# A change to a kernel

A Trainium2 kernel in Tile for eight cores. Each change is traced through the code before it is run; then its result is given, and at the end why.

## The inputs

From the reference program:

~~~python
D_MODEL = 1024
BATCH = 1
SEQ = 256
DEPTH = 2
HEAD_DIM = 64
Q_BLOCK = 128
A_HEADS = 4
A_QK = A_HEADS * 2 * HEAD_DIM
A_V = A_HEADS * 2 * HEAD_DIM
B_HEADS = 8
B_W = B_HEADS * HEAD_DIM
GRID_W = 64
NA_ROWS_MAX = 8
NA_COLS = 16
C_HEADS = 8
C_W = C_HEADS * HEAD_DIM
C_CONFIGS = ((128, 1), (512, 4), (2048, 16))
T5_BUCKETS = 32
T5_MAX_DIST = 1024
T5_HEADS = A_HEADS + C_HEADS
D_FF = 2816
N_BRANCH = 3
IN_SPLITS = [A_QK, A_QK, A_V, B_W, B_W, B_W, C_W, C_W, C_W]
IN_COLS = sum(IN_SPLITS) + N_BRANCH * D_MODEL
EPS = 1e-6
kernel_name = "hybrid_gated_diff_na_dilated_encoder"
_drawn_inputs = setup_float32
def setup_float32(seed: int = 0) -> dict:
    key = jax.random.key(0)
    ks = jax.random.split(key, 26)
    nrm = lambda k, shape, s: jax.random.normal(k, shape, jnp.float32) * s
    gain = lambda k, shape: 1.0 + 0.05 * jax.random.normal(k, shape, jnp.float32)
    D = D_MODEL
    return {
        "x": nrm(ks[0], (BATCH, SEQ, D), 1.0),
        "g_ff1": gain(ks[1], (DEPTH, D)),
        "w1_ff1": nrm(ks[2], (DEPTH, D, D_FF), D ** -0.5),
        "w3_ff1": nrm(ks[3], (DEPTH, D, D_FF), D ** -0.5),
        "w2_ff1": nrm(ks[4], (DEPTH, D_FF, D), D_FF ** -0.5),
        "g_mix": gain(ks[5], (DEPTH, D)),
        "w_in": nrm(ks[6], (DEPTH, D, IN_COLS), D ** -0.5),
        "lam_q1": nrm(ks[7], (DEPTH, HEAD_DIM), 0.1),
        "lam_k1": nrm(ks[8], (DEPTH, HEAD_DIM), 0.1),
        "lam_q2": nrm(ks[9], (DEPTH, HEAD_DIM), 0.1),
        "lam_k2": nrm(ks[10], (DEPTH, HEAD_DIM), 0.1),
        "subln_g": gain(ks[11], (DEPTH, 2 * HEAD_DIM)),
        "na_rpb": nrm(ks[12], (DEPTH, B_HEADS, 2 * NA_ROWS_MAX - 1, 2 * NA_COLS - 1), 0.5),
        "t5_table": nrm(ks[13], (T5_BUCKETS, T5_HEADS), 0.5),
        "w_br_a": nrm(ks[14], (DEPTH, A_V, D), A_V ** -0.5),
        "w_br_b": nrm(ks[15], (DEPTH, B_W, D), B_W ** -0.5),
        "w_br_c": nrm(ks[16], (DEPTH, C_W, D), C_W ** -0.5),
        "w_o": nrm(ks[17], (DEPTH, D, D), D ** -0.5),
        "g_ff2": gain(ks[18], (DEPTH, D)),
        "w1_ff2": nrm(ks[19], (DEPTH, D, D_FF), D ** -0.5),
        "w3_ff2": nrm(ks[20], (DEPTH, D, D_FF), D ** -0.5),
        "w2_ff2": nrm(ks[21], (DEPTH, D_FF, D), D_FF ** -0.5),
        "g_final": gain(ks[22], (D,)),
    }
def setup_float32(seed=0):
    import zlib
    import numpy as np
    out = dict(_drawn_inputs(seed))
    spreads = {}
    factors = {'lam_q2': 5.341}
    for name, (base, spread) in spreads.items():
        noise = np.random.default_rng([zlib.crc32(name.encode()), seed]).standard_normal(out[name].shape)
        drawn = base * np.exp(spread * noise) if base else spread * noise
        out[name] = __import__('jax').numpy.asarray(drawn.astype(out[name].dtype))
    for name, factor in factors.items():
        out[name] = (out[name] * factor).astype(out[name].dtype)
    return out
def setup_inputs():
    return {k: jnp.asarray(v).astype(jnp.bfloat16) for k, v in setup_float32(0).items()}
~~~

## The kernel

This version passes the check below.

~~~python
import math
from contextlib import ExitStack
import ml_dtypes
import numpy as np
import concourse.bass as bass
from concourse import mybir
BF = mybir.dt.bfloat16
F32 = mybir.dt.float32
I32 = mybir.dt.int32
ALU = mybir.AluOpType
ACT = mybir.ActivationFunctionType
AX = mybir.AxisListType
GROUPS = [list(range(8))]
NEG = -1.0e30
EPS = 1e-6
MAGIC = 1597463007
C2, C1, C0 = (float(c) for c in np.polyfit(*(lambda t: (t, t ** -0.5))(1.0 + 0.0715 * np.cos((np.arange(64) + 0.5) * np.pi / 64)), 2))
CORES = ("core_a", "core_b", "hbm")
def input_shard_spec():
    cols = (None, None, CORES)
    return {
        "w1_ff1": cols, "w3_ff1": cols, "w2_ff1": (None, CORES, None),
        "w1_ff2": cols, "w3_ff2": cols,
        "w_o": cols, "w_br_a": cols, "w_br_b": cols, "w_br_c": cols,
        "g_mix": (None, CORES), "g_ff2": (None, CORES), "g_final": (CORES,),
    }
def t5_buckets(rel):
    rel = np.asarray(rel)
    n = np.abs(rel)
    nf = np.maximum(n, 1).astype(np.float32)
    large = 8 + (np.log(nf / np.float32(8)) / np.float32(math.log(1024 / 8)) * np.float32(8)).astype(np.int32)
    large = np.minimum(large, 15)
    return np.where(rel > 0, 16, 0) + np.where(n < 8, n, large)
def constants():
    parts, at = [], {}
    def put(name, a):
        full = np.zeros((128, a.shape[1]), np.float32)
        full[: a.shape[0]] = a
        at[name] = (sum(p.shape[1] for p in parts), a.shape[1])
        parts.append(full)
    eye = np.eye(128, dtype=np.float32)
    put("eye", eye)
    put("flip", eye[::-1])
    e64 = np.eye(64, dtype=np.float32)
    put("flip2", np.concatenate([e64[::-1], e64[::-1]], 1))
    put("eye2", np.concatenate([e64, e64], 0))
    c = 63 - np.arange(128) % 64
    start = np.clip(c - 8, 0, 48)
    kc = np.arange(64)
    ok = (kc[None] >= start[:, None]) & (kc[None] < start[:, None] + 16)
    put("keep", ok.astype(np.float32))
    put("drop", np.where(ok, 0.0, NEG).astype(np.float32))
    rel = np.arange(512) - 255
    mult = (np.abs(rel) <= 64) * 1 + (rel % 4 == 0) * 1 + (rel % 16 == 0) * 1
    logc = np.where(mult > 0, np.log(np.maximum(mult, 1)), NEG).astype(np.float32)
    hi = logc.astype(ml_dtypes.bfloat16).astype(np.float32)
    hot = (t5_buckets(rel)[None] == np.arange(32)[:, None]).astype(np.float32)
    hot = np.concatenate([hot, hi[None], (logc - hi)[None]], 0)
    return np.concatenate(parts, 1).astype(ml_dtypes.bfloat16), at, hot.astype(ml_dtypes.bfloat16)
def kernel(tc, ins, outs):
    nc = tc.nc
    out = outs[0]
    V, S, T = nc.vector, nc.scalar, nc.tensor
    table, at, hot_np = constants()
    table_d = nc.inline_tensor(table, name="ctab")
    hot_d = nc.inline_tensor(hot_np, name="chot")
    with ExitStack() as st:
        wp = st.enter_context(tc.sbuf_pool(name="weights", bufs=1))
        ap = st.enter_context(tc.sbuf_pool(name="acts", bufs=1))
        rp = st.enter_context(tc.sbuf_pool(name="rot", bufs=2))
        r1 = st.enter_context(tc.sbuf_pool(name="half", bufs=1))
        pm = st.enter_context(tc.psum_pool(name="pm", bufs=3))
        py = st.enter_context(tc.psum_pool(name="py", bufs=2))
        px = st.enter_context(tc.psum_pool(name="px", bufs=3))
        dp = st.enter_context(tc.tile_pool(name="dram", bufs=1, space=bass.MemoryType.DRAM))
        st.enter_context(tc.manual_schedule())
        pidv = nc.vector.partition_id()
        def bank(pool=pm, tag="mm"):
            return pool.tile([128, 512], F32, name=tag)
        grow = ap.tile([1, 1024], BF, name="grow")
        S.dma_start(out=grow[:], in_=ins["g_ff1"][0:1, :])
        ctab = ap.tile([128, table.shape[1]], BF, name="ctab")
        eye = ap.tile([128, 128], BF, name="eye")
        S.dma_start(out=eye[:], in_=table_d[:, 0:128])
        hot = ap.tile([34, 512], BF, name="hot")
        S.dma_start(out=hot[:], in_=hot_d[:, :])
        tab2 = ap.tile([34, 2], BF, name="tab2")
        V.memset(tab2[:, 0:1], 0.0)
        V.memset(tab2[:, 1:2], 1.0)
        x_nat = [r1.tile([128, 8, 128], BF, name=f"fo{t}")[:].rearrange("p k r -> p (k r)") for t in range(2)]
        def const(name, p=128):
            if name == "eye":
                return eye[0:p, :]
            o, n = at[name]
            return ctab[0:p, o:o + n]
        issued, queued, mm = [], [], [None]
        def load(dst, src):
            queued.append((dst, src))
        def pump(n, few=3, after=None):
            why = mybir.DependencyInfo(mybir.DependencyClass.Sync, mybir.DependencyReason.DATA)
            for _ in range(min(n, len(queued))):
                dst, src = queued.pop(0)
                i = nc.sync.dma_start(out=dst, in_=src)
                if few and len(issued) >= few:
                    tc.add_manual_dep(i.ins, issued[-few].ins.name, why, reason="few loads in flight")
                if after is not None:
                    tc.add_manual_dep(i.ins, after.ins.name, why, reason="the links are wanted before")
                    after = None
                issued.append(i)
        W = {}
        qa = ap.tile([128, 2, 128], BF, name="qa")
        qb = ap.tile([128, 2, 128], BF, name="qb")
        qc = ap.tile([128, 2, 128], BF, name="qc")
        vt = ap.tile([128, 2, 384], BF, name="vt")
        kt = ap.tile([128, 2, 256], BF, name="kt")
        wbc = [[wp.tile([128, 8, 128], BF, name=f"{z}{l}") for z in ("wb", "wc")] for l in range(2)]
        ones = ap.tile([128, 128], BF, name="ones")
        V.memset(ones[:], 1.0)
        for z in (qa[:], qb[:], qc[:], vt[:]):
            V.memset(z, 0.0)
        def load_ff(name, l, first=False):
            w1 = wp.tile([128, 8, 352], BF, name=f"w1_{name}{l}")
            w3 = wp.tile([128, 8, 352], BF, name=f"w3_{name}{l}")
            w2 = wp.tile([128, 3, 1024], BF, name=f"w2_{name}{l}")
            s1 = ins[f"w1_{name}"][l].rearrange("(k p) f -> p k f", p=128)
            s3 = ins[f"w3_{name}"][l].rearrange("(k p) f -> p k f", p=128)
            if first:
                load(x_nat[0], ins["x"][0, 0:128, :])
            for q in range(2):
                ks = slice(4 * q, 4 * q + 4)
                load(w1[:, ks, :], s1[:, ks, :])
                load(w3[:, ks, :], s3[:, ks, :])
            if first:
                load(x_nat[1], ins["x"][0, 128:256, :])
            if (name, l) == ("ff2", 1):
                s2 = ins["w2_ff2"][1, :, bass.ds(pid * 128, 128)].rearrange("(r q) d -> r q d", r=8)
                w2 = w2[:].rearrange("p c (r d) -> p c r d", r=8)
                for h in range(2):
                    rs = slice(4 * h, 4 * h + 4)
                    for c in range(2):
                        load(w2[:, c, rs, :], s2[rs, c:256:2, :].rearrange("r p d -> p r d"))
                load(w2[0:96, 2, :, :], s2[:, 256:352, :].rearrange("r p d -> p r d"))
            else:
                s2 = ins["w2_ff2"][l, bass.ds(pid * 352, 352), :] if name == "ff2" else ins["w2_ff1"][l]
                load(w2[:, 0:2, :], s2[0:256, :].rearrange("(p c) d -> p c d", p=128))
                load(w2[0:96, 2, :], s2[256:352, :])
            W[name, l] = (w1, w3, w2)
        def load_mix(l):
            w = wp.tile([128, 8, 1152], BF, name=f"win{l}")
            src = ins["w_in"][l].rearrange("(k p) c -> p k c", p=128)
            wv = w[:, :, 0:768].rearrange("p k (t c) -> p k t c", t=3)
            ha = pid // 2
            def halves(dst, s):
                for q in range(2):
                    load(dst[:, 4 * q:4 * q + 4], s[:, 4 * q:4 * q + 4])
            for t in (1, 0, 2):
                halves(wv[:, :, t, 0:128], src[:, :, bass.ds(ha * 128 + 512 * t, 128)])
                load(wv[:, :, t, 128:192], src[:, :, bass.ds(pid * 64 + 1536 + 512 * t, 64)])
                load(wv[:, :, t, 192:256], src[:, :, bass.ds(pid * 64 + 3072 + 512 * t, 64)])
            for n in range(3):
                halves(w[:, :, 768 + 128 * n:896 + 128 * n], src[:, :, bass.ds(pid * 128 + 4608 + 1024 * n, 128)])
            wa = wp.tile([128, 4, 128], BF, name=f"wa{l}")
            wb, wc = wbc[l]
            load(wb[0:64, :, :], ins["w_br_b"][l].rearrange("(h p) d -> p h d", p=64))
            load(wc[64:128, :, :], ins["w_br_c"][l].rearrange("(h p) d -> p h d", p=64))
            load(wa[:], ins["w_br_a"][l].rearrange("(h p) d -> p h d", p=128))
            wo = wp.tile([128, 8, 128], BF, name=f"wo{l}")
            halves(wo[:], ins["w_o"][l].rearrange("(r p) d -> p r d", p=128))
            W["mix", l] = (w, wa, wb, wc, wo)
        load_ff("ff1", 0, first=True)
        pump(8, 0)
        nc.sync.dma_start(out=ctab[:], in_=table_d[:, :])
        pid = nc.sync.partition_id()
        pidp = nc.gpsimd.partition_id()
        fhl = ap.tile([2, 2, 512], BF, name="fhl")
        fd = dp.tile([4, 512], BF, name="fd")
        x_own = ap.tile([128, 2, 128], BF, name="x_own")
        gown = ap.tile([128, 8], BF, name="gown")
        lam_in = ap.tile([128, 2, 4, 64], BF, name="lam_in")
        bias_b = ap.tile([128, 2, 2, 4, 64], BF, name="bias_b")
        bias_a = ap.tile([64, 2, 256], BF, name="bias_a")
        bias_c = ap.tile([128, 2, 2, 256], BF, name="bias_c")
        gfin = ap.tile([128, 128], BF, name="gfin")
        GI = {("mix", 0): 0, ("mix", 1): 1, ("ff2", 0): 2, ("ff2", 1): 3, ("ff1", 1): 4}
        small = nc.gpsimd.dma_start
        def own_loads():
            i = small(out=tab2[0:32, 0:1], in_=ins["t5_table"][:, bass.ds(pidp // 2, 1)])
            tc.add_manual_dep(i.ins, issued[3].ins.name, mybir.DependencyInfo(mybir.DependencyClass.Sync, mybir.DependencyReason.DATA), reason="the first weights go first")
            small(out=tab2[0:32, 1:2], in_=ins["t5_table"][:, bass.ds(pidp + 4, 1)])
            small(out=x_own[:], in_=ins["x"][0, :, bass.ds(pidp * 128, 128)].rearrange("(t p) d -> p t d", p=128))
            small(out=gown[:, 0:2], in_=ins["g_mix"][:, :].rearrange("l p -> p l"))
            small(out=gown[:, 4:5], in_=ins["g_ff1"][1, bass.ds(pidp * 128, 128)].unsqueeze(1))
            small(out=gown[:, 2:4], in_=ins["g_ff2"][:, :].rearrange("l p -> p l"))
            small(out=gown[:, 5:7], in_=ins["subln_g"][:, :].rearrange("l p -> p l"))
        def grid_bias_loads(half):
            rpb = ins["na_rpb"]
            for P in range(2):
                src = rpb[0].flatten()[bass.ds(pidp * 465 + (6 - 2 * half + P) * 31 - 48, 1)]
                for l in range(2):
                    small(out=bias_b[64 * P:64 * P + 64, l, half, :, :], in_=bass.AP(tensor=src.tensor, offset=src.offset + 3720 * l, ap=[[1, 64], [31, 4], [1, 64]]))
        def position_store():
            small(out=fd[:].rearrange("(a b) f -> a b f", a=2), in_=fhl[:])
        def bias_loads():
            src = fd[0:1, bass.ds((1 - pidp % 2) * 64, 256)]
            small(out=bias_a[:], in_=bass.AP(tensor=src.tensor, offset=src.offset, ap=[[1, 64], [128, 2], [1, 256]]))
            fda = fd[:]
            for b in range(2):
                small(out=bias_c[:, :, b, :], in_=bass.AP(tensor=fda.tensor, offset=fda.offset + (2 + b) * 512, ap=[[1, 128], [128, 2], [1, 256]]))
        def lambda_loads():
            for i, nm in enumerate(("lam_q1", "lam_k1", "lam_q2", "lam_k2")):
                small(out=lam_in[:, :, i, :], in_=ins[nm][:, :].partition_broadcast(128))
        def final_loads():
            nc.sync.dma_start(out=gfin[:], in_=ins["g_final"][:].partition_broadcast(128))
        def rsqrt_cols(v, rows=128):
            y = rp.tile([128, 1], F32, name="rs_y")[0:rows]
            t = rp.tile([128, 1], F32, name="rs_t")[0:rows]
            r = rp.tile([128, 1], F32, name="rs_r")[0:rows]
            V.tensor_scalar(y.bitcast(I32), v.bitcast(I32), -0.5, float(MAGIC), op0=ALU.mult, op1=ALU.add)
            V.tensor_scalar(t, y, v, y, op0=ALU.mult, op1=ALU.mult)
            V.tensor_scalar(r, t, C2, C1, op0=ALU.mult, op1=ALU.add)
            V.tensor_scalar(r, r, t, C0, op0=ALU.mult, op1=ALU.add)
            return y, r
        def mean_eps(total, n):
            v = rp.tile([128, 1], F32, name="rs_v")
            V.tensor_scalar(v[:], total, 1.0 / n, EPS, op0=ALU.mult, op1=ALU.add)
            return v[:]
        class Norm:
            pass
        def newton(nm, column=False):
            y, t = rsqrt_cols(nm.v)
            nm.dg = rp.tile([128, 128], BF, name="diag")
            V.tensor_scalar(nm.dg[:], const("eye"), y, t, op0=ALU.mult, op1=ALU.mult)
            if column:
                nm.rs = rp.tile([128, 1], F32, name="rs")
                V.tensor_tensor(nm.rs[:], y, t, op=ALU.mult)
        def spread(nm):
            bp = bank(px, "x")
            T.matmul(bp[:, 0:128], ones[:], nm.dg[:], start=True, stop=True)
            nm.bc = rp.tile([128, 128], F32, name="bc")
            S.copy(nm.bc[:], bp[:, 0:128])
        N = [Norm(), Norm()]
        gcol = ap.tile([128, 8], F32, name="gcol")
        junk = ap.tile([128, 1024], BF, name="junk")
        def first_gain():
            b = bank(px, "x")
            for k in range(8):
                T.matmul(b[:, k:k + 1], grow[0:1, 128 * k:128 * k + 128], ones[0:1, 0:1], start=k == 0, stop=k == 7)
            V.tensor_copy(gcol[:], b[:, 0:8])
        def zeros():
            for l in range(2):
                nc.gpsimd.memset(wbc[l][0][64:128, :, :], 0.0)
                nc.gpsimd.memset(wbc[l][1][0:64, :, :], 0.0)
        def first(t):
            h = rp.tile([128, 8, 128], BF, name=f"xall{t}")
            for q in range(2):
                b = bank(py, "y")
                for k in range(4):
                    T.matmul(b[:, 128 * k:128 * k + 128], x_nat[t][:, 512 * q + 128 * k:512 * q + 128 * k + 128], const("eye"), start=k == 0, stop=k == 3)
                if q:
                    for k in range(4):
                        S.activation(h[:, 4 + k, :], b[:, 128 * k:128 * k + 128], ACT.Copy, scale=gcol[:, 4 + k:5 + k])
                    continue
                V.tensor_tensor(h[:, 4 * q:4 * q + 4, :], b[:].rearrange("p (k r) -> p k r", k=4), gcol[:, 4 * q:4 * q + 4].unsqueeze(2).to_broadcast([128, 4, 128]), op=ALU.mult)
            N[t].x = h
        def first_stat(t):
            ssq = rp.tile([128, 1], F32, name="ssq")
            S.activation(junk[:], x_nat[t], ACT.Square, accum_out=ssq[:])
            N[t].v = mean_eps(ssq[:], 1024)
        def positions():
            fps = bank(px, "x")
            T.matmul(fps[0:2, :], tab2[:], hot[:], start=True, stop=True)
            V.tensor_copy(fhl[:, 0, :], fps[0:2, :])
            V.tensor_tensor(fhl[:, 1, :], fps[0:2, :], fhl[:, 0, :], op=ALU.subtract)
        load_mix(0)
        pump(3, 0)
        pump(9)
        own_loads()
        first_gain()
        first(0)
        first_stat(0)
        FC = (128, 128, 96)
        xres = [ap.tile([128, 128], F32, name=f"xres{t}") for t in range(2)]
        gvec = ap.tile([128, 8], F32, name="gvec")
        gsc = ap.tile([128, 5], F32, name="gsc")
        reye = {scale: ap.tile([128, 128], F32, name=f"reye{int(1 / scale)}") for scale in (0.25, 0.5)}
        def own_residual():
            V.tensor_copy(gvec[:, 0:7], gown[:, 0:7])
            for c0, n, scale in ((0, 2, 0.25), (2, 2, 0.5), (4, 1, 0.25)):
                V.tensor_scalar(gsc[:, c0:c0 + n], gown[:, c0:c0 + n], scale, None, op0=ALU.mult)
            for scale, e in reye.items():
                V.tensor_scalar(e[:], const("eye"), 1.0 / scale, None, op0=ALU.mult)
            b = bank(px, "x")
            for t in range(2):
                T.matmul(b[:, 128 * t:128 * t + 128], x_own[:, t, :], const("eye"), start=t == 0, stop=t == 1)
            for t in range(2):
                V.tensor_copy(xres[t][:], b[:, 128 * t:128 * t + 128])
        coef = ap.tile([128, 2], F32, name="coef")
        gsub = ap.tile([128, 2], F32, name="gsub")
        def tables():
            bb = bias_b[:].rearrange("p l h r k -> p (l h r) k")
            V.tensor_tensor(bb, bb, const("keep").unsqueeze(1).to_broadcast([128, 16, 64]), op=ALU.mult)
            V.tensor_tensor(bb, bb, const("drop").unsqueeze(1).to_broadcast([128, 16, 64]), op=ALU.add)
            for l in range(2):
                lam_init = 0.8 - 0.6 * math.exp(-0.3 * l)
                pr = ap.tile([128, 2, 64], F32, name=f"lampr{l}")
                sm = ap.tile([128, 4], F32, name=f"lamsm{l}")
                V.tensor_tensor(pr[:], lam_in[:, l, 0:4:2, :], lam_in[:, l, 1:4:2, :], op=ALU.mult)
                V.reduce_sum(sm[:, 0:2], pr[:], axis=AX.X)
                S.activation(sm[:, 2:4], sm[:, 0:2], ACT.Exp)
                V.memset(coef[:, l:l + 1], 1.0)
                V.tensor_scalar(coef[64:128, l:l + 1], sm[64:128, 3:4], sm[64:128, 2:3], -lam_init, op0=ALU.subtract, op1=ALU.add)
                V.tensor_scalar(gsub[:, l:l + 1], gvec[:, 5 + l:6 + l], 1.0 - lam_init, None, op0=ALU.mult)
        class Gather:
            def __init__(self, scale, gcol, weights, base=0, sizes=FC):
                self.scale, self.gcol, self.weights, self.sizes = scale, gcol, weights, sizes
                self.ga = [[r1.tile([128, 8, 128], BF, name=f"ga{t}{base + c}") for c in range(len(sizes))] for t in range(2)]
                self.xall = [rp.tile([128, 8, 128], BF, name=f"xall{t}") for t in range(2)]
                self.sall = [rp.tile([128, 8, 1], F32, name=f"sall{t}") for t in range(2)]
                outs = [z[:] for t in range(2) for z in (*self.ga[t], self.xall[t], self.sall[t])]
                self.ctx = tc.collective(replica_groups=GROUPS, shared_outs=outs, sems=len(outs))
                self.cc = self.ctx.__enter__()
                self.used = 0
                self.b = [None, None]
            def gather(self, dst, src, n=128):
                inc = self.cc.remote_dma_broadcast_einops(dst[0:n], src[0:n], remote_sem=self.cc.sems[self.used], repeat="R p f -> S p R f")
                self.cc.wait_inc(self.cc.sems[self.used], inc, acquire=[dst[0:n]])
                self.used += 1
            def send(self, t, c, g):
                self.gather(self.ga[t][c], g, self.sizes[c])
            def residual(self, t):
                self.b[t] = bank(px, "x")
                if self.gcol is None:
                    T.matmul(self.b[t][:, 0:128], xres[t][:], reye[self.scale][:], start=True, stop=False)
                else:
                    T.matmul(self.b[t][:, 0:128], reye[self.scale][:], xres[t][:], start=True, stop=False)
            def add(self, t, c):
                n = self.sizes[c]
                for r in range(8):
                    w, g = self.weights(r, c), self.ga[t][c][0:n, r, :]
                    if self.gcol is None:
                        w, g = g, w
                    mm[0] = T.matmul(self.b[t][:, 0:128], w, g, start=False, stop=(c == len(self.sizes) - 1 and r == 7))
            def emit(self, t):
                b = self.b[t]
                xg = r1.tile([128, 128], BF, name=f"xg{t}")
                V.tensor_scalar(xg[:], b[:, 0:128], gsc[:, self.gcol:self.gcol + 1], None, op0=ALU.mult)
                sq = r1.tile([128, 128], BF, name=f"sq{t}")
                S.activation(sq[:], b[:, 0:128], ACT.Square, scale=self.scale)
                self.gather(self.xall[t], xg)
                N[t] = Norm()
                N[t].x, N[t].sq, N[t].b = self.xall[t], sq, b
            def keep(self, t):
                V.tensor_scalar(xres[t][:], N[t].b[:, 0:128], self.scale, None, op0=ALU.mult)
            def stat(self, t):
                sp = bank(px, "x")
                T.matmul(sp[:, 0:1], N[t].sq[:], ones[:, 0:1], start=True, stop=True)
                ss = r1.tile([128, 1], F32, name=f"ss{t}")
                V.tensor_copy(ss[:], sp[:, 0:1])
                self.gather(self.sall[t], ss)
            def close(self):
                self.ctx.__exit__(None, None, None)
            def variance(self, t):
                j = rp.tile([128, 8], F32, name="rs_j")
                v = rp.tile([128, 1], F32, name="rs_v")
                V.tensor_scalar(j[:], self.sall[t][:, :, 0], 1.0 / 1024, EPS / 8, op0=ALU.mult, op1=ALU.add, accum_out=v[:])
                return v[:]
            def scales(self, t, column=False):
                N[t].v = self.variance(t)
                newton(N[t], column)
            def sums(self, column=False):
                last = len(self.sizes) - 1
                for t in range(2):
                    self.residual(t)
                for c in range(last + 1):
                    self.add(0, c)
                self.emit(0)
                for c in range(last):
                    self.add(1, c)
                self.stat(0)
                self.add(1, last)
                self.emit(1)
                self.keep(0)
                self.stat(1)
                self.keep(1)
                self.scales(0, column)
        class Exchange:
            def __init__(self, scale, gcol, buf):
                self.scale, self.gcol = scale, gcol
                self.ya = [r1.tile([128, 8, 128], BF, name=f"ga{t}{buf}") for t in range(2)]
                self.xall = [rp.tile([128, 8, 128], BF, name=f"xall{t}") for t in range(2)]
                self.sall = [rp.tile([128, 8, 1], F32, name=f"sall{t}") for t in range(2)]
                outs = [z[:] for t in range(2) for z in (self.ya[t], self.xall[t], self.sall[t])]
                self.ctx = tc.collective(replica_groups=GROUPS, shared_outs=outs, sems=6)
                self.cc = self.ctx.__enter__()
            def send(self, t, y):
                cc = self.cc
                inc = cc.remote_dma_broadcast_einops(self.ya[t][:], y[:], remote_sem=cc.sems[t], rearrange="R p S f -> S p R f")
                cc.wait_inc(cc.sems[t], inc, acquire=[self.ya[t][:]])
            def sum(self, t):
                cc = self.cc
                b = bank(px, "x")
                T.matmul(b[:, 0:128], reye[self.scale][:], xres[t][:], start=True, stop=False)
                for r in range(8):
                    T.matmul(b[:, 0:128], const("eye"), self.ya[t][:, r, :], start=False, stop=r == 7)
                xg = r1.tile([128, 128], BF, name=f"xg{t}")
                V.tensor_scalar(xg[:], b[:, 0:128], gsc[:, self.gcol:self.gcol + 1], None, op0=ALU.mult)
                sq = r1.tile([128, 128], BF, name=f"sq{t}")
                S.activation(sq[:], b[:, 0:128], ACT.Square, scale=self.scale)
                inc = cc.remote_dma_broadcast_einops(self.xall[t][:], xg[:], remote_sem=cc.sems[2 + t], repeat="R p f -> S p R f")
                cc.wait_inc(cc.sems[2 + t], inc, acquire=[self.xall[t][:]])
                N[t] = Norm()
                N[t].x, N[t].sq, N[t].b = self.xall[t], sq, b
            def keep(self, t):
                V.tensor_scalar(xres[t][:], N[t].b[:, 0:128], self.scale, None, op0=ALU.mult)
            def stat(self, t):
                cc = self.cc
                sp = bank(px, "x")
                T.matmul(sp[:, 0:1], N[t].sq[:], ones[:, 0:1], start=True, stop=True)
                ss = r1.tile([128, 1], F32, name=f"ss{t}")
                V.tensor_copy(ss[:], sp[:, 0:1])
                inc = cc.remote_dma_broadcast_einops(self.sall[t][:], ss[:], remote_sem=cc.sems[4 + t], repeat="R p f -> S p R f")
                cc.wait_inc(cc.sems[4 + t], inc, acquire=[self.sall[t][:]])
            def close(self):
                self.ctx.__exit__(None, None, None)
            def scales(self, t, column=False):
                j = rp.tile([128, 8], F32, name="rs_j")
                v = rp.tile([128, 1], F32, name="rs_v")
                V.tensor_scalar(j[:], self.sall[t][:, :, 0], 1.0 / 1024, EPS / 8, op0=ALU.mult, op1=ALU.add, accum_out=v[:])
                N[t].v = v[:]
                newton(N[t], column)
        def ff(name, l, t, X=None, hooks={}, kparts=1):
            run = lambda k: [f() for f in hooks.get(k, ())]
            w1, w3, w2 = W[name, l]
            gs = []
            h = N[t].x
            bs = [bank() for c in range(3)]
            def up(c, j, k0, k1):
                n = FC[c]
                cols = slice(256, 352) if c == 2 else bass.ds(c, 128, step=2)
                for k in range(k0, k1):
                    T.matmul(bs[c][0:n, 128 * j:128 * j + 128], (w1, w3)[j][:, k, cols], h[:, k, :], start=(k == 0 and j == 0), stop=(k == 7 and j == 1))
            def act(c):
                n = FC[c]
                s = rp.tile([128, 2, 128], BF, name="s")
                V.tensor_tensor(s[0:n], bs[c][0:n, 0:256].rearrange("p (a r) -> p a r", a=2), N[t].bc[0:n].unsqueeze(1).to_broadcast([n, 2, 128]), op=ALU.mult)
                th = rp.tile([128, 128], F32, name="th")
                S.activation(th[0:n], s[0:n, 0, :], ACT.Tanh, scale=0.5)
                return n, th, s
            def prod(n, th, s):
                u = rp.tile([128, 128], BF, name="u")
                V.tensor_tensor(u[0:n], s[0:n, 0, :], s[0:n, 1, :], op=ALU.mult)
                return n, th, u
            def gate(c, n, th, u):
                g = rp.tile([128, 128], BF, name=f"g{c}")
                V.scalar_tensor_tensor(g[0:n], th[0:n], 1.0, u[0:n], op0=ALU.add, op1=ALU.mult)
                gs.append(g)
                if X:
                    X.send(t, c, g)
            if kparts > 1:
                for c in range(3):
                    for j in range(2):
                        up(c, j, 0, 4)
                run("part")
            k0 = 0 if kparts == 1 else 4
            for j in range(2):
                up(0, j, k0, 8)
            run("up0")
            for j in range(2):
                up(1, j, k0, 8)
            run("up1")
            a0 = prod(*act(0))
            up(2, 0, k0, 8)
            a1 = act(1)
            gate(0, *a0)
            run("mid")
            a1 = prod(*a1)
            up(2, 1, k0, 8)
            a2 = act(2)
            gate(1, *a1)
            gate(2, *prod(*a2))
            run("up2")
            if X:
                return None
            ys = [bank(py, "y"), bank(py, "y")]
            for c in range(3):
                for j in range(8):
                    mm[0] = T.matmul(ys[j // 4][:, 128 * (j % 4):128 * (j % 4) + 128], w2[0:FC[c], c, 128 * j:128 * j + 128], gs[c][0:FC[c], :], start=(c == 0 and j % 4 == 0), stop=(c == 2 and j % 4 == 3))
                if c == 0:
                    run("down0")
            y = r1.tile([128, 8, 128], BF, name=f"y{t}")
            for q in range(2):
                S.copy(y[:, 4 * q:4 * q + 4, :].rearrange("p k r -> p (k r)"), ys[q][:])
            run("down")
            return y
        def qkv(l, t, hooks):
            w = W["mix", l][0]
            h = N[t].x
            b = bank()
            order = (256, 384, 0, 128)
            for i, c0 in enumerate(order):
                for k in range(8):
                    T.matmul(b[:, c0:c0 + 128], w[:, k, c0:c0 + 128], h[:, k, :], start=(i == 0 and k == 0), stop=(i == 3 and k == 7))
            hooks[0]()
            bv = bank()
            for k in range(8):
                T.matmul(bv[:, 0:256], h[:, k, :], w[:, k, 512:768], start=k == 0, stop=k == 7)
            hooks[1]()
            bc, rs = N[t].bc, N[t].rs
            V.tensor_tensor(kt[:, :, 128 * t:128 * t + 128], b[:, 256:512].rearrange("p (a r) -> p a r", a=2), bc[:].unsqueeze(1).to_broadcast([128, 2, 128]), op=ALU.mult)
            par = pidv % 2
            for m in range(2):
                ps = slice(64 * m, 64 * m + 64)
                V.scalar_tensor_tensor(qa[ps, t, 64 * m:64 * m + 64], b[ps, bass.ds(par * 64, 64)], 0.125, bc[ps, bass.ds(par * 64, 64)], op0=ALU.mult, op1=ALU.mult)
            V.scalar_tensor_tensor(qb[0:64, t, :], b[0:64, 128:256], 0.125, bc[0:64], op0=ALU.mult, op1=ALU.mult)
            V.scalar_tensor_tensor(qc[64:128, t, :], b[64:128, 128:256], 0.125, bc[64:128], op0=ALU.mult, op1=ALU.mult)
            S.activation(vt[:, t, 0:192], bv[:, 0:192], ACT.Copy, scale=rs[:, 0:1])
            S.activation(vt[:, t, 320:384], bv[:, 192:256], ACT.Copy, scale=rs[:, 0:1])
        def gates(l, t, hold=False):
            w = W["mix", l][0]
            h = N[t].x
            b = bank()
            def part(n):
                for k in range(8):
                    T.matmul(b[:, 128 * n:128 * n + 128], w[:, k, 768 + 128 * n:896 + 128 * n], h[:, k, :], start=(n == 0 and k == 0), stop=(n == 2 and k == 7 and not hold))
            return b, part
        def warm(b, n, end=False):
            for i in range(n):
                T.matmul(b[:, 384:512], const("eye"), const("eye"), start=False, stop=end and i == n - 1)
        def gates_act(t, b):
            z = r1.tile([128, 3, 128], BF, name=f"z{t}")
            V.tensor_tensor(z[:], b[:, 0:384].rearrange("p (n r) -> p n r", n=3), N[t].bc[:].unsqueeze(1).to_broadcast([128, 3, 128]), op=ALU.mult)
            tg = r1.tile([128, 384], F32, name=f"tg{t}")
            S.activation(tg[:], z[:].rearrange("p n r -> p (n r)"), ACT.Tanh, scale=0.5)
            return tg
        def scores_a(l, t):
            b = bank()
            T.matmul(b[:, 0:256], const("flip2", 64), bias_a[:, 1 - t, :], start=True, stop=False)
            T.matmul(b[:, 0:256], qa[:, t, :], kt[:, 0, :], start=False, stop=True)
            return b
        def scores_bc(l, t):
            b = bank(py, "y")
            T.matmul(b[:, 0:256], const("flip"), bias_b[:, l, t, :, :].rearrange("p r k -> p (r k)"), start=True, stop=False)
            T.matmul(b[:, 256:512], const("flip"), bias_c[:, 1 - t, 0, :], start=False, stop=False)
            T.matmul(b[:, 256:512], const("flip"), bias_c[:, 1 - t, 1, :], start=False, stop=False)
            T.matmul(b[:, 0:256], qb[:, t, :], kt[:, 1, :], start=False, stop=False)
            T.matmul(b[:, 256:512], qc[:, t, :], kt[:, 1, :], start=False, stop=True)
            return b
        def row_max(b, n, name):
            nm = rp.tile([128, 2], F32, name="nm" + name)
            V.tensor_reduce(nm[:, 0:n], b[:, 0:256 * n].rearrange("p (a k) -> p a k", a=n), axis=AX.X, op=ALU.max, negate=True)
            return nm
        def exps(b, nm, n, name):
            p = rp.tile([128, n, 256], BF, name="p" + name)
            den = rp.tile([128, 2], F32, name="den" + name)
            for i in range(n):
                S.activation(p[:, i, :], b[:, 256 * i:256 * i + 256], ACT.Exp, bias=nm[:, i:i + 1], scale=1.0, accum_out=den[:, i:i + 1])
            return p, den
        def inverse(den, n, name):
            rd = rp.tile([128, 2], F32, name="rd" + name)
            V.reciprocal(rd[:, 0:n], den[:, 0:n])
            return rd
        def diag_a(l, rd):
            da = rp.tile([128, 64], BF, name="da")
            V.tensor_scalar(da[:], const("eye2"), rd[:, 0:1], coef[:, l:l + 1], op0=ALU.mult, op1=ALU.mult)
            return da
        def turn_a(p, da):
            b = bank()
            for kh in range(2):
                T.matmul(b[:, 64 * kh:64 * kh + 64], p[:, 0, 128 * kh:128 * kh + 128], da[:], start=kh == 0, stop=kh == 1)
            return b
        def diag_bc(rd):
            db = rp.tile([128, 2, 128], BF, name="db")
            for i in range(2):
                V.tensor_scalar(db[:, i, :], const("eye"), rd[:, i:i + 1], None, op0=ALU.mult)
            return db
        def turn_bc(p, db):
            pt = bank()
            for kh in range(2):
                for i in range(2):
                    T.matmul(pt[:, 256 * kh + 128 * i:256 * kh + 128 * i + 128], p[:, i, 128 * kh:128 * kh + 128], db[:, i, :], start=(kh == 0 and i == 0), stop=(kh == 1 and i == 1))
            sb = rp.tile([128, 512], BF, name="sb")
            S.copy(sb[:], pt[:])
            return sb
        def values_bc(t, sb):
            ob = bank(px, "x")
            for kh in range(2):
                for i in range(2):
                    T.matmul(ob[:, 0:128], vt[:, kh, 128 + 128 * i:256 + 128 * i], sb[:, 256 * kh + 128 * i:256 * kh + 128 * i + 128], start=(kh == 0 and i == 0), stop=(kh == 1 and i == 1))
            o = r1.tile([128, 128], BF, name=f"obc{t}")
            S.copy(o[:], ob[:, 0:128])
            return o
        def copy_a(sa, t, turned):
            V.tensor_copy(sa[:, :, t, :], turned[:, 0:128].rearrange("p (kh q) -> p kh q", kh=2))
        def values_a(sa):
            b = bank(px, "x")
            for kh in range(2):
                T.matmul(b[:, 0:128], sa[:, kh, :, :], vt[:, kh, 0:128], start=kh == 0, stop=kh == 1)
            on = rp.tile([128, 128], BF, name="on")
            sq = rp.tile([128, 128], F32, name="sqa")
            ss = rp.tile([128, 1], F32, name="ssa")
            of = rp.tile([128, 128], F32, name="of")
            V.tensor_copy(of[:], b[:, 0:128])
            V.scalar_tensor_tensor(sq[:], of[:], 1.0, of[:], op0=ALU.mult, op1=ALU.mult, accum_out=ss[:])
            nc.gpsimd.tensor_copy(on[:], of[:])
            return on, ss
        def norm_a(l, on, ss):
            y, t = rsqrt_cols(mean_eps(ss[:], 128))
            dg = rp.tile([128, 128], BF, name="dga")
            V.tensor_scalar(dg[:], const("eye"), y, t, op0=ALU.mult, op1=ALU.mult)
            bt = bank(px, "x")
            T.matmul(bt[:, 0:128], on[:], dg[:], start=True, stop=True)
            o = r1.tile([128, 128], BF, name="oa")
            V.tensor_scalar(o[:], bt[:, 0:128], gsub[:, l:l + 1], None, op0=ALU.mult)
            return o
        def merge(l, t, oa, obc, tg):
            _, wa, wb, wc, wo = W["mix", l]
            b = bank()
            for i, w in enumerate((wb, wc)):
                for h in range(8):
                    T.matmul(b[:, 128 + 128 * i:256 + 128 * i], w[:, h, :], obc[:, h, :], start=(i == 0 and h == 0), stop=False)
            for h in range(4):
                T.matmul(b[:, 0:128], wa[:, h, :], oa[:, 2 * h:2 * h + 2, 64 * t:64 * t + 64], start=False, stop=h == 3)
            gm = rp.tile([128, 384], F32, name="gm")
            m1 = rp.tile([128, 128], F32, name="m1")
            m = r1.tile([128, 128], BF, name=f"m{t}")
            V.scalar_tensor_tensor(gm[:, 128:384], tg[:, 128:384], 1.0, b[:, 128:384], op0=ALU.add, op1=ALU.mult)
            V.scalar_tensor_tensor(gm[:, 0:128], tg[:, 0:128], 1.0, b[:, 0:128], op0=ALU.add, op1=ALU.mult)
            V.tensor_tensor(m1[:], gm[:, 128:256], gm[:, 256:384], op=ALU.add)
            V.tensor_tensor(m[:], m1[:], gm[:, 0:128], op=ALU.add)
            return m
        def ff_stage(name, l, pend, gcol, buf, column=False):
            own = {"up1": [lambda: spread(N[1])]}
            if pend is None:
                hooks = {"part": [lambda: newton(N[0])], "up0": [lambda: spread(N[0]), lambda: first(1)], "up2": [lambda: first_stat(1), lambda: newton(N[1])]}
                own = {"up0": [positions, own_residual], "up1": [lambda: spread(N[1])]}
            elif isinstance(pend, Gather):
                hooks = {"up0": [lambda: pend.scales(1)], "up1": [lambda: spread(N[0])]}
            else:
                hooks = {"up1": [lambda: spread(N[0])], "mid": [lambda: pend.sum(1)], "up2": [lambda: pend.keep(1)], "down0": [lambda: pend.stat(1)], "down": [lambda: pend.scales(1)]}
            if pend:
                pump(3, 3, mm[0])
            y = ff(name, l, 0, None, hooks, kparts=1 if pend else 2)
            if pend:
                pend.close()
            X = Exchange(0.25, gcol, buf)
            X.send(0, y)
            if pend is None:
                grid_bias_loads(0)
            hooks = {**own, "mid": [lambda: X.sum(0)], "up2": [lambda: X.keep(0)], "down0": [lambda: X.stat(0)], "down": [lambda: X.scales(0, column)]}
            y = ff(name, l, 1, None, hooks)
            X.send(1, y)
            if pend is None:
                position_store()
                bulk_loads()
            return X
        def bulk_loads():
            pump(11)
            load_ff("ff2", 0)
            load_ff("ff1", 1)
            load_mix(1)
            load_ff("ff2", 1)
            final_loads()
            pump(14 + 18)
        def mix_stage(l, X):
            if l:
                pump(99, 3, mm[0])
            qkv(l, 0, (lambda: (X.sum(1), spread(N[0])), lambda: (X.stat(1), X.keep(1), X.close())))
            if l == 0:
                bias_loads()
                grid_bias_loads(1)
                lambda_loads()
                zeros()
            g0, part = gates(l, 0)
            for n in range(3):
                part(n)
            X.scales(1, True)
            if l == 0:
                tables()
            tg = [gates_act(0, g0)]
            qkv(l, 1, (lambda: spread(N[1]), lambda: None))
            sa = [scores_a(l, t) for t in range(2)]
            sb = [scores_bc(l, t) for t in range(2)]
            na = [row_max(sa[t], 1, "a") for t in range(2)]
            pa = [exps(sa[t], na[t], 1, "a") for t in range(2)]
            da = [diag_a(l, inverse(pa[0][1], 1, "a"))]
            nb = [row_max(sb[0], 2, "b")]
            da.append(diag_a(l, inverse(pa[1][1], 1, "a")))
            nb.append(row_max(sb[1], 2, "b"))
            pb = [exps(sb[t], nb[t], 2, "b") for t in range(2)]
            g1, part = gates(l, 1, True)
            part(0)
            sat = rp.tile([128, 2, 2, 64], BF, name="sa")
            for t in range(2):
                copy_a(sat, t, turn_a(pa[t][0], da[t]))
                warm(g1, 4)
            part(1)
            db0 = diag_bc(inverse(pb[0][1], 2, "b"))
            on, ss = values_a(sat)
            sb0 = turn_bc(pb[0][0], db0)
            part(2)
            db1 = diag_bc(inverse(pb[1][1], 2, "b"))
            sb1 = turn_bc(pb[1][0], db1)
            warm(g1, 4)
            ob = [values_bc(0, sb0)]
            oa = norm_a(l, on, ss)
            ob.append(values_bc(1, sb1))
            warm(g1, 10, True)
            tg.append(gates_act(1, g1))
            ball = [r1.tile([128, 8, 128], BF, name=f"ga{t}0") for t in range(2)]
            oall = r1.tile([128, 8, 128], BF, name="ga02")
            with tc.collective(replica_groups=GROUPS, shared_outs=[oall[:], ball[0][:], ball[1][:]], sems=3) as cc:
                for i, (dst, src) in enumerate(((ball[0], ob[0]), (oall, oa), (ball[1], ob[1]))):
                    inc = cc.remote_dma_broadcast_einops(dst[:], src[:], remote_sem=cc.sems[i], repeat="R p f -> S p R f")
                    cc.wait_inc(cc.sems[i], inc, acquire=[dst[:]])
            wo = W["mix", l][4]
            X = Gather(0.5, GI["ff2", l], lambda r, c: wo[:, r, :], 1, (128,))
            for t in range(2):
                X.send(t, 0, merge(l, t, oall, ball[t], tg[t]))
            X.sums()
            return X
        X = ff_stage("ff1", 0, None, GI["mix", 0], 0, True)
        X = mix_stage(0, X)
        X = ff_stage("ff2", 0, X, GI["ff1", 1], 1)
        X = ff_stage("ff1", 1, X, GI["mix", 1], 2, True)
        pend = mix_stage(1, X)
        pend.close()
        w2 = W["ff2", 1][2]
        X = Gather(0.25, None, lambda r, c: w2[0:FC[c], c, r, :])
        ff("ff2", 1, 0, X, {"up0": [lambda: pend.scales(1)], "up1": [lambda: spread(N[0])]})
        ff("ff2", 1, 1, X, {"up1": [lambda: spread(N[1])]})
        def finish(t):
            X.residual(t)
            for c in range(3):
                X.add(t, c)
            b = X.b[t]
            xf = r1.tile([128, 128], BF, name=f"xg{t}")
            fq = r1.tile([128, 128], BF, name=f"sq{t}")
            fs = r1.tile([128, 1], F32, name=f"ss{t}")
            V.scalar_tensor_tensor(xf[:], b[:, 0:128], 0.25, gfin[:], op0=ALU.mult, op1=ALU.mult)
            S.activation(fq[:], b[:, 0:128], ACT.Square, scale=0.25, accum_out=fs[:])
            X.gather(X.xall[t], xf)
            X.gather(X.sall[t], fs)
        def store(t):
            y, r = rsqrt_cols(X.variance(t))
            fo = r1.tile([128, 8, 128], BF, name=f"fo{t}")
            for q in range(2):
                V.tensor_scalar(fo[:, 4 * q:4 * q + 4, :], X.xall[t][:, 4 * q:4 * q + 4, :], y, r, op0=ALU.mult, op1=ALU.mult)
                nc.sync.dma_start(out=out[0, 128 * t:128 * t + 128, 512 * q:512 * q + 512], in_=fo[:, 4 * q:4 * q + 4, :].rearrange("p k r -> p (k r)"))
        finish(0)
        finish(1)
        X.close()
        for t in range(2):
            store(t)
~~~

## The check

Each version is built for the chip and then run in the instruction-level simulator with its race detector on. The run must end, and the outputs must be finite and agree with the reference within bounds. A version can fail by a data race, a semaphore race, a deadlock, NaN or inf, wrong values, a read of memory that it has not written, or a refusal by the build. The simulator fills memory that was never written with NaN and refuses most reads of bytes that still belong to an earlier tile. Tile gives a tile its slot at its first write; tiles of one tag take their slots in the order in which the code first writes them, while other ready work may be reordered; a deadlock over slots is found when the kernel is built.

## Change 1, to the kernel above

~~~diff
--- before.py
+++ after.py
@@ -208,7 +208,7 @@
                 small(out=bias_c[:, :, b, :], in_=bass.AP(tensor=fda.tensor, offset=fda.offset + (2 + b) * 512, ap=[[1, 128], [128, 2], [1, 256]]))
         def lambda_loads():
             for i, nm in enumerate(("lam_q1", "lam_k1", "lam_q2", "lam_k2")):
-                small(out=lam_in[:, :, i, :], in_=ins[nm][:, :].partition_broadcast(128))
+                nc.sync.dma_start(out=lam_in[:, :, i, :], in_=ins[nm][:, :].partition_broadcast(128))
         def final_loads():
             nc.sync.dma_start(out=gfin[:], in_=ins["g_final"][:].partition_broadcast(128))
         def rsqrt_cols(v, rows=128):
@@ -296,10 +296,11 @@
                 V.tensor_copy(xres[t][:], b[:, 128 * t:128 * t + 128])
         coef = ap.tile([128, 2], F32, name="coef")
         gsub = ap.tile([128, 2], F32, name="gsub")
-        def tables():
+        def mask_tables():
             bb = bias_b[:].rearrange("p l h r k -> p (l h r) k")
             V.tensor_tensor(bb, bb, const("keep").unsqueeze(1).to_broadcast([128, 16, 64]), op=ALU.mult)
             V.tensor_tensor(bb, bb, const("drop").unsqueeze(1).to_broadcast([128, 16, 64]), op=ALU.add)
+        def lambda_tables():
             for l in range(2):
                 lam_init = 0.8 - 0.6 * math.exp(-0.3 * l)
                 pr = ap.tile([128, 2, 64], F32, name=f"lampr{l}")
@@ -632,7 +633,7 @@
             own = {"up1": [lambda: spread(N[1])]}
             if pend is None:
                 hooks = {"part": [lambda: newton(N[0])], "up0": [lambda: spread(N[0]), lambda: first(1)], "up2": [lambda: first_stat(1), lambda: newton(N[1])]}
-                own = {"up0": [positions, own_residual], "up1": [lambda: spread(N[1])]}
+                own = {"up0": [positions, own_residual, position_store], "up1": [lambda: spread(N[1])]}
             elif isinstance(pend, Gather):
                 hooks = {"up0": [lambda: pend.scales(1)], "up1": [lambda: spread(N[0])]}
             else:
@@ -650,11 +651,14 @@
             y = ff(name, l, 1, None, hooks)
             X.send(1, y)
             if pend is None:
-                position_store()
+                bias_loads()
+                grid_bias_loads(1)
                 bulk_loads()
             return X
         def bulk_loads():
-            pump(11)
+            pump(6)
+            lambda_loads()
+            pump(5)
             load_ff("ff2", 0)
             load_ff("ff1", 1)
             load_mix(1)
@@ -666,21 +670,19 @@
                 pump(99, 3, mm[0])
             qkv(l, 0, (lambda: (X.sum(1), spread(N[0])), lambda: (X.stat(1), X.keep(1), X.close())))
             if l == 0:
-                bias_loads()
-                grid_bias_loads(1)
-                lambda_loads()
                 zeros()
             g0, part = gates(l, 0)
             for n in range(3):
                 part(n)
             X.scales(1, True)
-            if l == 0:
-                tables()
             tg = [gates_act(0, g0)]
             qkv(l, 1, (lambda: spread(N[1]), lambda: None))
             sa = [scores_a(l, t) for t in range(2)]
+            na = [row_max(sa[t], 1, "a") for t in range(2)]
+            if l == 0:
+                mask_tables()
+                lambda_tables()
             sb = [scores_bc(l, t) for t in range(2)]
-            na = [row_max(sa[t], 1, "a") for t in range(2)]
             pa = [exps(sa[t], na[t], 1, "a") for t in range(2)]
             da = [diag_a(l, inverse(pa[0][1], 1, "a"))]
             nb = [row_max(sb[0], 2, "b")]
~~~

### Trace

1. The hunks, in order.
- `lambda_loads`: the four broadcasts into `lam_in[:, :, i, :]` go from `nc.gpsimd` to `nc.sync`.
- `tables()` is split into `mask_tables()` (`bias_b`) and `lambda_tables()` (`lampr`, `lamsm`, `coef`, `gsub`).
- First `ff_stage`, `own["up0"]`: `position_store` joins after `positions` and `own_residual` (`fhl` to DRAM `fd`).
- The end of that stage: `bias_loads()` and `grid_bias_loads(1)` replace `position_store()` (`bias_a`, `bias_c`, `bias_b[:, :, 1]`).
- `bulk_loads`: `pump(11)` becomes `pump(6)`, `lambda_loads()`, `pump(5)`.
- `mix_stage`: three load calls and `tables()` leave; `na` moves ahead of `scores_bc`; for layer 0 the two table functions run between them.

2. Lambda loads on the sync queue. Is the operand legal there? The destination slice is `[128, 2, 64]` BF; the source is `[2, 64]` broadcast over 128 partitions, bf16 since `setup_inputs` casts everything. The Trainium skill's DMA page ties casts and accumulates to the GpSimd path; this DMA does neither and is not a transpose. A source may repeat, and each destination element is named once. Rows of 128 bytes, 256 per DMA, are far below 65,535 descriptors per engine. `final_loads` already sends a broadcast of the same form from sync. Legal.

3. The pump count. `load_ff("ff1", 0, first=True)` queues x0, four w1/w3 halves, x1 and two w2 parts: 8, all taken by `pump(8, 0)`. `load_mix(0)` queues 3 × 4 = 12 qkv parts, 3 × 2 = 6 gate parts, wb, wc, wa, and 2 for wo: 23. `pump(3, 0)` and `pump(9)` take 12, leaving 11. `pump(6)` takes the gate parts and `pump(5)` the five others, so the queue empties just as with 11. The lambda DMAs are not appended to `issued`, so `issued[-few]` still names the same loads. `issued[3]` in `own_loads` is untouched.

4. Could sync block ahead of the lambda loads for ever? The six gate loads wait only on loads three places earlier; the mix weights are first-written bufs=1 tiles. The `after` argument is absent here. `lam_in` is also written for the first time, so the lambda DMAs have no earlier reader to wait for. No wait returns to the Vector engine; progress is assured.

5. `position_store` in the hook. Which call runs `own`? `hooks = {**own, ...}` belongs to `ff(name, l, 1, None, hooks)`, and its keys `"mid"`, `"up2"`, `"down0"`, `"down"` do not overwrite `"up0"`. Within `run("up0")`, `positions` first writes `fhl[:, 0, :]` and `fhl[:, 1, :]`, so both halves exist. `own_residual` follows, then the store reads `fhl`, two partitions of `[2, 512]`, into `fd` viewed as `[2, 2, 512]`: shapes agree, and all four rows of `fd` are written. The Vector-to-DMA read dependency is between two tiles that Tile tracks.

6. Does the store block the GpSimd queue in a cycle? It waits for V's two copies, which wait for `T.matmul(fps[0:2, :], tab2[:], hot[:])`, which waits for the `tab2` loads. Those were issued from GpSimd in `own_loads`, well before. `X.send(0, y)` comes before the store in code order. `X.sum(0)` at `"mid"` comes after, and nothing in `positions` depends on the exchange. If the broadcasts are issued from GpSimd too, the store only delays them by local work, on each core alike. No loop.

7. `bias_loads` is now near its producer. Are its reads of `fd` ordered behind the store? Same-queue order is not completion order: the DMA page says a dependent DMA must wait on the first one's semaphore. Both APs are built with `tensor=src.tensor` or `fda.tensor`, from slices of the DRAM tile `fd`, so the read names the same tensor as the write and Tile records a read-after-write dependency with a completion wait. In the former order too the store and the loads were both GpSimd DMAs without a written wait, so only that tracked dependency could have ordered them. The offsets: `(1 - pidp % 2) * 64` is 0 or 64; the last element for `bias_a` is 64 + 63 + 128 + 255 = 510 within a row of 512. For `bias_c` it is 127 + 128 + 255 = 510 within rows 2 and 3. In bounds.

8. These loads now sit inside the open Exchange, between `X.send(1, y)` and `X.sum(1)`. Could that stall the cores? For its data, `bias_loads` waits on the local store only; `grid_bias_loads(1)` reads an input and writes bytes of `bias_b` not yet touched. `grid_bias_loads(0)` already runs inside this same context. Neither raises `cc.sems`, so the collective's counts for sends, sums and stats stay as written.

9. Removal from `mix_stage`: `zeros()` stays, and its memsets cover `wb[64:128]` and `wc[0:64]`, disjoint from the weight loads on the other halves. No memset relied on the removed DMAs.

10. The late mask. First reader of `bias_b`: `scores_bc`, via `bias_b[:, l, t, :, :]`. `mask_tables()` precedes both calls, after all four `grid_bias_loads` writes for each half. `scores_a` needs only `bias_a`, `qa` and `kt`, so nothing reads an unmasked table. For layer 1 the table is already masked, and `if l == 0` keeps the mask from being applied twice.

11. The lambda tables. `coef` is first read in `diag_a`, after `pa`; `gsub` in `norm_a`, later still. `gvec[:, 5 + l]` was written in `own_residual`. `lam_in` is written in code before its read. The Exp in `lambda_tables` precedes those in `exps` on ScalarE and waits only on `reduce_sum`.

12. Banks and slots. At `scores_a` two "mm" slots of three are live, earlier ones having all their readers traced. Does `row_max` now collide with TensorE? It reads "mm" banks, while `scores_bc` writes "y" banks, and live tiles do not share a bank. The `nma` tiles remain two first writes with bufs=2, in the same order, so rotation is unchanged. V's chain is scores_a, row_max, mask; T's `scores_bc` waits on the mask and V waits on nothing after it until `nb`. No cycle, in either layer. Numbers: the same arithmetic on the same operands.

13. Names: `tables` has no caller left; `position_store`, `bias_loads` and the split functions are all defined before the stages run. SBUF tiles do not change.

14. Weighing: the riskiest new access is the read of `fd` soon after its store; it closes on `tensor=src.tensor` over the tracked tile `fd`. The mask before `scores_bc` closes on code order. The remaining doubt is unseen queue handling of DMAs inside the collective. The forecast is that the version passes.

Verdict before the run: it passes the check (chance of passing: 88 in 100).

### Result

The version passed the check.

## Why change 1 passed

A near version read memory that it had not written, or went out of bounds:

~~~text
concourse.bass_interp.WorkerFailure: Worker process crashed during simulation: 4 (exit code 1), 5 (exit code 1), 7 (exit code 1), 8 (exit code 1)
Worker 4 raised RuntimeError: Attempt to read data for sbuf tensor fhl_164 (id: 26) accessed memory that's uninitialized
(The other workers' errors are in this exception's `raised`, and on stderr.)
~~~

From that version to this one:

~~~diff
--- before.py
+++ after.py
@@ -634,5 +634,5 @@
             if pend is None:
                 hooks = {"part": [lambda: newton(N[0])], "up0": [lambda: spread(N[0]), lambda: first(1)], "up2": [lambda: first_stat(1), lambda: newton(N[1])]}
-                own = {"up0": [positions, own_residual], "up1": [lambda: spread(N[1])]}
+                own = {"up0": [positions, own_residual, position_store], "up1": [lambda: spread(N[1])]}
             elif isinstance(pend, Gather):
                 hooks = {"up0": [lambda: pend.scales(1)], "up1": [lambda: spread(N[0])]}
@@ -648,5 +648,4 @@
             if pend is None:
                 grid_bias_loads(0)
-                position_store()
             hooks = {**own, "mid": [lambda: X.sum(0)], "up2": [lambda: X.keep(0)], "down0": [lambda: X.stat(0)], "down": [lambda: X.scales(0, column)]}
             y = ff(name, l, 1, None, hooks)
~~~

The change could most easily have broken at the store of `fhl`. `position_store` copies `fhl` to `fd`, and only `positions` writes `fhl`, through `V.tensor_copy(fhl[:, 0, :], fps[0:2, :])` and the subtraction into `fhl[:, 1, :]`. `positions` is a hook: it runs inside `ff(name, l, 1, None, hooks)`.

The near version called `position_store()` after `grid_bias_loads(0)`, before that `ff` call, so the store was traced with no earlier write to depend on. Its run reports a read of `fhl_164` that is "uninitialized". The message does not name the reader, but it is the store: the only other reader, the subtraction, follows its write in `positions`, and the two versions differ only in where the store is called.

This version's `own = {"up0": [positions, own_residual, position_store], ...}` puts the store after both halves are written. `bias_loads()` follows that `ff`, so its reads of `fd` come after the store in code order, on the same tile. The deciding rule is from the code and the message: dependencies follow traced order, and a read placed before its only write has nothing to wait for.

The late mask holds too: `mask_tables()` follows every `grid_bias_loads` call and precedes both `scores_bc` calls.

On a chip. No chip run of this version is shown, and a pass in the simulator leaves that open.

The trace in hindsight. The forecast was right. Step 5 decided it, by placing the store behind both writes of `fhl`; step 7 closed the next link, `fd`.

Step 10 is false in "First reader of `bias_b`: `scores_bc`" and "nothing reads an unmasked table": `mask_tables` reads the unmasked `bb` first and masks it in place.

Step 12 is false in "V waits on nothing after it until `nb`": the write of `coef` waits for ScalarE's Exp in `sm`, and `inverse(pa[0][1], 1, "a")` waits for `exps`. There is still no cycle, since from V those need only `reduce_sum` and `na`, both earlier on V.

Three smaller slips change nothing. Step 5 says "between two tiles", but that dependency is on `fhl` alone. Step 6 says "V's two copies", but they are one copy and one subtraction. Step 10 says that `scores_a` needs only `bias_a`, `qa` and `kt`, but it also reads `const("flip2", 64)`.

The pump counts (23, 12, 11) and the bound of 510 recount correctly. The run settles, in the simulator, the doubt about DMAs inside the collective.

To carry over. When a store is moved ahead in a kernel whose producer runs as a hook, find the call that actually runs the hook and check that the store is traced after it, not merely after the hook list is built.
